# A change to a kernel

A Trainium2 kernel in raw Bass. Each change is traced through the code before it is run; then its result is given, and at the end why.

## The inputs

From the reference program:

~~~python
D_MODEL = 2048
BATCH = 1
SEQ = 256
DEPTH = 1
N_Q_HEADS = 16
N_KV_HEADS = 4
Q_GROUP = N_Q_HEADS // N_KV_HEADS
HEAD_DIM = 128
WINDOW = 128
BLOCK = 128
ATTN_WIDTH = N_Q_HEADS * HEAD_DIM
KV_WIDTH = N_KV_HEADS * HEAD_DIM
SSM_WIDTH = D_MODEL // 2
SSM_GROUP = 16
SSM_GROUPS = SSM_WIDTH // SSM_GROUP
SSM_STATE = 64
DT_MIN = 1e-3
DT_MAX = 1e-1
PEER_HEADS = 8
N_KEYS = 128
N_EXPERTS = N_KEYS * N_KEYS
PEER_QDIM = 256
PEER_HALF = PEER_QDIM // 2
PEER_TOPK = 16
PEER_TOKEN_BLOCK = 128
RMS_EPS = 1e-6
IN_WIDTH = ATTN_WIDTH + 2 * KV_WIDTH + SSM_WIDTH + 2 * D_MODEL
IN_SPLITS = (ATTN_WIDTH, ATTN_WIDTH + KV_WIDTH, ATTN_WIDTH + 2 * KV_WIDTH,
             ATTN_WIDTH + 2 * KV_WIDTH + SSM_WIDTH,
             ATTN_WIDTH + 2 * KV_WIDTH + SSM_WIDTH + D_MODEL)
DEPTH_2 = 2
GRID_W = 64
CTX_LEN = 256
Q_BLOCK = 128
ROPE_THETA = 10000.0
EPS = 1e-6
ALPHA = (2 * DEPTH_2) ** 0.25
BETA = (8 * DEPTH_2) ** -0.25
N_EVEN = (DEPTH_2 + 1) // 2
N_ODD = DEPTH_2 // 2
def setup_inputs(seed=0):
    out = dict(first_inputs(seed))
    for name, value in second_inputs(seed + 1).items():
        if name != "x":
            out[name + "_2"] = value
    return out
def setup_inputs(seed=0):
    import zlib
    import numpy as np
    out = dict(_drawn_inputs(seed))
    spreads = {}
    factors = {'mix_norm_g': 4.524,
     'q_norm_g': 8.0,
     'k_norm_g': 8.0,
     'attn_sink': 5.251,
     'ssm_a_re': 8.0,
     'ssm_b_re': 3.213,
     'ssm_b_im': 3.174,
     'ssm_c_re': 3.206,
     'ssm_c_im': 3.2,
     'ffn_norm_g': 3.051,
     'ctx_2': 8.0,
     'c_ctx_2': 4.546,
     'b_mod_2': 8.0,
     'a_q_norm_2': 8.0,
     'a_w_qb_2': 8.0,
     'a_kv_norm_2': 8.0,
     'a_w_kvb_2': 4.862,
     'c_w_in_2': 3.08,
     'c_q_norm_2': 8.0,
     'c_k_norm_2': 8.0,
     'c_w_out_2': 2.977}
    for name, (base, spread) in spreads.items():
        noise = np.random.default_rng([zlib.crc32(name.encode()), seed]).standard_normal(out[name].shape)
        drawn = base * np.exp(spread * noise) if base else spread * noise
        out[name] = __import__('jax').numpy.asarray(drawn.astype(out[name].dtype))
    for name, factor in factors.items():
        out[name] = (out[name] * factor).astype(out[name].dtype)
    return out
~~~

## The kernel

This version passes the check below. Parts that the changes do not touch are left out, as marked.

~~~python
from contextlib import ExitStack
import concourse.bass as bass
from concourse import mybir
import numpy as np
F32 = mybir.dt.float32
F32R = mybir.dt.float32r
U32 = mybir.dt.uint32
ALU = mybir.AluOpType
ACT = mybir.ActivationFunctionType
AX = mybir.AxisListType.X
P = 128
T = 256
D = 2048
KC = D // P
# ... lines 15 to 22 left out
ALPHA = float(4 ** 0.25)
# ... lines 24 to 37 left out
G0, N0, A0 = {}, {}, {}
# ... lines 39 to 58 left out
NVEC = (_v + 7) // 8 * 8
# ... lines 60 to 68 left out
class Tile:
    def __init__(self, phase, j, i=None, per=0, dper=None, acc=1, skip=0):
        self.i, self.gs = i, per
        self.ns = per if dper is None else dper
        g0 = G0[phase] + j + skip
        self.slot, self.g0 = g0 % RING, g0
        pat = MIXED.get(phase, [True])
        jd = sum(pat[t % len(pat)] for t in range(j + skip))
        self.n0 = N0[phase] + jd
        self.par = self.n0 % 2
        self.a0 = A0[phase] + (4 * jd if phase.startswith("mla") else jd)
    def loaded(self):
        return at(16 * (self.g0 // RING + 1), self.i, 16 * self.gs // RING)
    def done(self):
        return at(self.g0 + 1, self.i, self.gs)
    def bank(self):
        return self.a0 % 4
    def bank_free(self):
        return at(self.a0 // 4 + 1, self.i, self.ns // 4)
    def next(self):
        t = Tile.__new__(Tile)
        t.i, t.gs, t.ns, t.n0 = self.i, self.gs, self.ns, self.n0 + 1
        t.g0 = DENSE_AT[t.n0] if t.n0 < NDENSE else None
        t.slot = t.g0 % RING if t.g0 is not None else None
        t.par = t.n0 % 2
        return t
class Sig:
    def __init__(self, eng, sem):
        self.eng, self.sem, self.n, self.i, self.per, self.start = eng, sem, 0, None, 0, 0
    def inc(self, ins):
        ins.then_inc(self.sem, 1)
        self.n += 1
        return ins
    def now(self):
        return at(self.n, self.i, self.per)
    def link(self, ins):
        self.inc(ins)
        self.eng.wait_ge(self.sem, self.now())
class Loop:
# ... lines 108 to 115 left out
    def __exit__(self, *a):
        if a[0] is None:
            for s, per in self.sigs.items():
                assert s.n - s.start == per, (s.sem, s.n - s.start, per)
                s.n, s.i = s.start + per * self.times, None
        return self.f.__exit__(*a)
def build(nc, stream, vecs, consts, x_in, ctx_in, ssm_b, ssm_c, subkeys, out):
    es = ExitStack()
    with es:
# ... lines 125 to 127 left out
        def place(name, shape, dt, off):
            n = int(np.prod(shape[1:])) * 4
            assert base + off + n <= top, (name, off + n, top - base)
            mem[name] = nc.alloc_sbuf_tensor_at(name, shape, dt, offset=base + off)
            return mem[name]
        K = 1024
# ... lines 134 to 140 left out
        mods = place("mods", [P, 2, 48, 2], F32, o + 1792)
        Dd = (base + o + 1792 + 768 + 191) // 256 * 256 + 64 - base
# ... lines 143 to 157 left out
        cs = small[:, 32:64].rearrange("p (k s) -> p k s", s=2)
# ... lines 159 to 203 left out
        N2 = 2 * T
        xc = place("xc", [P, KC, T], F32, Dd + 16 * K)
        h2_hi = place("h2_hi", [P, KC, N2], F32R, Dd + 32 * K)
        h2_lo = place("h2_lo", [P, KC, N2], F32R, Dd + 64 * K)
        hm = place("hm", [P, KC, N2], F32, Dd + 96 * K)
        mx = place("mx", [P, KC, N2], F32, Dd + 96 * K)
        XX = place("XX", [P, KC, N2], F32, Dd)
        lat = place("lat", [P, 8, N2], F32, Dd)
        rk = place("rk", [P, N2], F32, Dd + 16 * K)
        CT = Dd + 18 * K
        lsq = place("lsq", [P, 2, N2], F32, CT)
        lrt = place("lrt", [P, 2, N2], F32, CT + 4 * K)
        cvc = place("cvc", [P, N2], F32, CT + 8 * K)
        cvu = place("cvu", [P, 2, T + 8], F32, CT + 10 * K)
        cva = place("cva", [P, N2], F32, CT)
        cvg = place("cvg", [P, N2], F32, CT + 2 * K)
        lh = place("lh", [P, 8, N2], F32R, Dd + 32 * K)
        ll = place("ll", [P, 8, N2], F32R, Dd + 48 * K)
        qn = place("qn", [P, 4, N2], F32, Dd + 64 * K)
        kn = place("kn", [P, 4, N2], F32, Dd + 72 * K)
        vn = place("vn", [P, 4, N2], F32, Dd + 80 * K)
        mrt = place("mrt", [P, 2, N2], F32, Dd + 88 * K)
        mst = place("mst", [P, 2, 16], F32, Dd + 92 * K)
# ... lines 227 to 235 stand in the diff
        csp = place("csp", [P, KC, 32], F32, Dd)
        mtmp = place("mtmp", [P, 512], F32, Dd + 2 * K)
        modf = mods[:].rearrange("p l m s -> p (l m s)")
        x_save = nc.dram_tensor("x_save", [P, KC, T], F32).ap()
        g_out = nc.dram_tensor("g_out", [8, P, 32, 64], F32).ap()
        def xt(a, n=1):
            return XX[:, a:a + n, T:N2]
# ... lines 243 to 247 left out
        def md(layer, part, k, seq):
            return mods[:, layer, 16 * part + k, seq:seq + 1]
        def mdd(layer, part, k, seq):
            return mods[:, layer, bass.ds(k + 16 * part, 1), seq]
        def V(name, c=0, n=1):
            a = VEC[name][0] + c
            return vec[:, a:a + n]
        def Vd(name, c):
            return vec[:, bass.ds(c + VEC[name][0], 1)]
        def C(name, a=0, b=None):
            s, n = CONST[name]
            return cst[:, s + a:s + (n if b is None else b)]
        banks = es.enter_context(nc.psum_tensor("banks", [P, 8, 512], F32))
        def bank(b, n=512, a=0):
            return banks[:, b, a:a + n]
        sems = {}
        def S(name):
            if name not in sems:
                sems[name] = es.enter_context(nc.semaphore(name))
            return sems[name]
# ... lines 268 to 270 left out
        acc_free = [S(f"acc_free{b}") for b in range(4)]
        HALF = BLK // 2
        def hi_split(act, t):
            if t.g0 is None:
                return
            act.wait_ge(tile_loaded[t.slot], t.loaded())
            if t.n0 >= 2:
                act.wait_ge(mm_done, at(DENSE_AT[t.n0 - 2] + 1, t.i, t.gs))
            for h in range(2):
                s = slice(h * HALF, (h + 1) * HALF)
                act.copy(w_hi[:, t.par, s], ring[:, t.slot, s]).then_inc(hi_done, 1)
        def lo_split(eng, t, h):
# ... lines 283 to 286 left out
            eng.tensor_tensor(w_lo[:, t.par, s], ring[:, t.slot, s], w_hi[:, t.par, s].bitcast(F32),
                              ALU.subtract).then_inc(lo_done[h], 1)
# ... lines 289 to 291 left out
        def dense(pe, t, xh, xl, n=T, b=None, before={}):
            if b is None:
                b = t.bank()
                pe.wait_ge(acc_free[b], t.bank_free())
            pe.wait_ge(lo_done[1], at(t.n0 + 1, t.i, t.ns))
            for k in range(BLK):
                if k in before:
                    before[k]()
                if k == HALF:
                    pe.wait_ge(lo_done[0], at(t.n0 + 1, t.i, t.ns))
                for w, x in ((w_hi, xh), (w_lo, xh), (w_hi, xl)):
                    m = pe.matmul(bank(b, n), w[:, t.par, k], x(k), start=(k == 0 and w is w_hi and x is xh),
                                  stop=(k == BLK - 1 and x is xl))
            m.then_inc(mm_done, 1)
# ... lines 306 to 311 left out
        def dense_slot(c0, v):
            return Tile("mix", MIX * c0 + mix_at(v, 0))
        def gate_banks(n):
            b = 2 * (n % 4)
            return banks[:, b:b + 2, :].rearrange("p b (t r) -> p (b t) r", r=P)
        def of_group(n, i, s):
# ... lines 318 to 323 stand in the diff
            for q in range(2):
                sp.dma_start(X[:, 8 * q:8 * q + 8], x_in[:, 8 * q:8 * q + 8]).then_inc(S(f"x_in{q}"), 16)
            for r in range(RING):
                sp.dma_start(ring[:, r], stream[r]).then_inc(tile_loaded[r], 16)
            with sp.Fori(1, NTILES // RING, 1) as i:
                for r in range(RING):
                    sp.wait_ge(mm_done, (i - 1) * RING + (r + 1))
                    sp.dma_start(ring[:, r], stream[i * RING + r]).then_inc(tile_loaded[r], 16)
# ... lines 332 to 337 stand in the diff
            act.dma_start(vec[:], vecs).then_inc(S("in_ready"), 16)
            act.dma_start(cst[:, 0:2 * P], consts[:, 0:2 * P]).then_inc(S("in_ready"), 16)
            act.dma_start(cst[:, 2 * P:], consts[:, 2 * P:]).then_inc(S("cst_in"), 16)
            def norm_square(r, q, n, dst):
                act.activation(dst, X[:, q:q + n], ACT.Square).then_inc(S("sq_ready"), 1)
            def norm_root(r, n):
                act.wait_ge(S("sum_done"), n + 4 * r)
                act.activation(rs[:, 0], bank(6, T), ACT.Sqrt, bias=V("eps"), scale=1.0 / D)\
                    .then_inc(S("root"), 1)
            def sqrt_table():
                act.activation(small[:, 8:9], V("eps"), ACT.Sqrt)
            act.wait_ge(S("in_ready"), 32)
            sqrt_table()
# ... lines 351 to 358 left out
            def split_hi(src, dst, ready, done, n=4, w=4, b0=0):
                for q in range(n):
                    if ready is not None:
                        act.wait_ge(ready, q + 1 + b0)
                    act.copy(dst[:, w * q:w * q + w], src[:, w * q:w * q + w]).then_inc(done, 1)
# ... lines 364 to 367 left out
            def tables(c0):
                act.wait_ge(S("phs_ready"), c0 + 1)
                act.activation(tab[c0 % 2][:], ph[:, 0:2], ACT.Sin, scale=TURN).then_inc(S("tab_ready"), 1)
            for j in range(8):
                hi_split(act, Tile("u", j).next())
                if j == 0:
                    act.activation(cs[:], V("cvec", 0, 32).rearrange("p (k s) -> p k s", s=2), ACT.Silu)\
                        .then_inc(S("cs_ready"), 1)
                    act.activation(s5w[:, 0], V("ssm_ls", 0, 64), ACT.Exp).then_inc(S("s5_act"), 1)
                if j == 2:
                    act.wait_ge(S("s5_dve"), 1)
                    act.activation(s5_r, s5w[:, 1], ACT.Exp).then_inc(S("s5_act"), 1)
                    act.activation(s5w[:, 6:8], s5w[:, 4:6], ACT.Sin, scale=TURN).then_inc(S("s5_act"), 1)
# ... lines 381 to 384 left out
            def mod_out(b):
                act.wait_ge(mm_done, Tile("mix", MIX * (b // 3) + mix_at((1, 4, 7)[b % 3], 1)).done())
                act.copy(mtmp[:], bank(7)).then_inc(S("mod_out"), 1)
            def mod_back(b):
                act.wait_ge(S("mod_turned"), b + 1)
                act.copy(modf[:, 8 * b:8 * b + 8], bank(7, 8)).then_inc(S("mod_read"), 1)
# ... lines 391 to 399 left out
            def gelu(c0):
                act.wait_ge(S("y_ready"), c0 + 1)
# ... lines 402 to 431 left out
            act.dma_start(C("nd"), consts[:, _nd:_nd + 512]).then_inc(S("back"), 16)
            gelu(7)
            def squares(g):
# ... lines 435 to 437 left out
                act.activation(sq5[:, 1:5], qku[:, 4 * g:4 * g + 4], ACT.Square).then_inc(S("sq5_ready"), 1)
# ... lines 439 to 461 left out
            def o_hi(q):
                act.wait_ge(S("o_ready"), 4 * q + 4)
                act.copy(h_hi[:, 4 * q:4 * q + 4], qku[:, 4 * q:4 * q + 4]).then_inc(S("o_hi_done"), 1)
            for h in range(HEADS):
# ... lines 466 to 470 left out
                act.activation(st[:, 6:8], st[:, 2:4], ACT.Exp, bias=V("sink", h)).then_inc(S("exp_done"), 1)
                hi_split(act, t.next())
                act.wait_ge(S("ptr_done"), h + 1)
                act.copy(prt[:], bank(6)).then_inc(S("prt_ready"), 1)
# ... lines 475 to 486 left out
            for j in range(KC):
                hi_split(act, Tile("attno", j).next())
                act.wait_ge(S("merged_ready"), j + 1)
                act.copy(m_hi[:, j], gates[:, j]).then_inc(S("m_hi_done"), 1)
# ... lines 491 to 533 left out
            act.sem_inc(S("acts_done"), 1)
            def gates_low(n, i=None, s=0):
# ... lines 536 to 538 left out
                for t in range(8):
                    act.activation(g_lo[:, n % 2, t], oh1[:, n % 2, t].bitcast(F32), ACT.Copy,
                                   scale=gp[:, 1, tokens(n, i, s, t, 1)].bitcast(F32))
                act.activation(g_hi[:, n % 2, 7], oh1[:, n % 2, 7].bitcast(F32), ACT.Copy,
                               scale=gp[:, 0, tokens(n, i, s, 7, 1)].bitcast(F32)).then_inc(S("g_lo_ready"), 1)
# ... lines 544 to 572 left out
            act.dma_start(C("rm"), consts[:, CONST["rm"][0]:CONST["rm"][0] + 1024]).then_inc(S("back"), 16)
            act.dma_start(C("rg"), consts[:, CONST["rg"][0]:CONST["rg"][0] + 512]).then_inc(S("back"), 16)
# ... lines 575 to 593 left out
            def mixer_in_hi(n, seqs):
                for q in range(4):
                    act.wait_ge(S("hm_ready"), q + 1 + 4 * n)
                    act.copy(h2_hi[:, 4 * q:4 * q + 4], hm[:, 4 * q:4 * q + 4]).then_inc(S("hm_hi"), 1)
# ... lines 598 to 601 left out
            for k in range(8):
                if k >= 2:
                    act.wait_ge(S("lsum_done"), k - 1)
                act.activation(lsq[:, k % 2], lat[:, k], ACT.Square).then_inc(S("lsq_ready"), 1)
# ... lines 606 to 610 left out
            with act.Fori(0, 8, 1) as i:
# ... lines 612 to 616 left out
                act.copy(cvc[:], bank(tc.bank())).then_inc(S("cvc_ready"), 1)
# ... lines 618 to 627 left out
            for q in range(4):
                act.copy(lh[:, 2 * q:2 * q + 2], lat[:, 2 * q:2 * q + 2]).then_inc(S("lh_done"), 1)
            def m_exp(n):
# ... lines 631 to 637 left out
                for b in range(2):
                    m_ = act.activation(msc[:, 2, b * T:(b + 1) * T], bank(6, T, b * T), ACT.Exp,
                                        bias=mst[:, n % 2, 2 + b:3 + b], accum_out=mst[:, n % 2, 6 + b:7 + b])
                m_.then_inc(S("mexp_done"), 1)
            def mx_high(q):
                if q == 2:
                    act.wait_ge(S("mpv_read"), 4)
                act.copy(h2_hi[:, 4 * q:4 * q + 4], mx[:, 4 * q:4 * q + 4]).then_inc(S("mx_hi"), 1)
            for hh in range(2):
# ... lines 647 to 660 left out
                for n in range(4 * hh, 4 * hh + 4):
                    act.wait_ge(S("mtr_done"), n + 1)
                    for b in range(2):
                        act.copy(mpt[:, b], bank(b)).then_inc(S("mpt_act"), 1)
# ... lines 665 to 668 left out
            def act_out(name, layer, n):
                act.wait_ge(S("mixed"), 1 + layer)
                src = mx if layer == 0 else q1
                for q in range(0 if layer else 3, 4):
                    act.copy(h2_hi[:, 4 * q:4 * q + 4, 0:n], src[:, 4 * q:4 * q + 4]).then_inc(S("mx_hi"), 1)
                if layer == 0:
                    act.wait_ge(S("x_saved"), 16)
                    act.dma_start(XX[:, :, 0:T], x_save).then_inc(S("xx_loaded"), 16)
# ... lines 677 to 703 stand in the diff
                act.activation(xt(0, 2), k1[:, j].rearrange("p (a t) -> p a t", a=2), ACT.Square)\
                    .then_inc(S("ksq_ready"), 1)
                act.wait_ge(S("ksum_done"), j + 1)
                act.activation(xt(2, 2), bank(4).rearrange("p (a t) -> p a t", a=2), ACT.Sqrt, bias=V("eps"),
                               scale=1.0 / P).then_inc(S("kroot"), 1)
            for j in range(4):
                hi_split(act, Tile("k1", j).next())
            for j in range(4):
                hi_split(act, Tile("v1", j).next())
                k_head_act(j)
            def q_square(h):
# ... lines 715 to 718 left out
                act.activation(head_slot(h, SQ), bank(t.bank(), T), ACT.Square).then_inc(S("qsq_ready"), 1)
# ... lines 720 to 737 left out
            hi_split(act, Tile("attn1", 0).next())
            gate_silu(0)
            for h in range(HEADS):
                for b in range(2):
                    act.wait_ge(S("h1max_ready"), 2 * h + b + 1)
                    act.activation(xt(2 * b, 2), bank(4 + b).rearrange("p (a t) -> p a t", a=2), ACT.Exp,
                                   bias=st[:, b:b + 1], accum_out=st[:, 4 + b:5 + b]).then_inc(S("h1exp_done"), 1)
                if h + 1 < HEADS:
                    hi_split(act, Tile("attn1", h + 1).next())
                    gate_silu(h + 1)
# ... lines 748 to 756 stand in the diff
                for q in range(2):
                    c = slice(4 * q, 4 * q + 4)
                    pool.wait_ge(S("h_hi_done"), 4 * r + q + 1)
                    pool.tensor_tensor(h_lo[:, c], ht[:, c], h_hi[:, c].bitcast(F32), ALU.subtract)\
                        .then_inc(S("h_pool"), 1)
            lo_split(pool, Tile("u", 0), 0)
            norm_lo(0)
# ... lines 764 to 825 left out
            for ph_ in ("up0", "down1", "up1"):
                with pool.Fori(0, 16, 1) as i:
# ... lines 828 to 831 left out
            with pool.Fori(0, 8, 1) as i:
                for j in range(4):
                    lo_split(pool, Tile("conv", j, i, 4).next(), 0)
            with pool.Fori(0, 2, 1) as i:
                for j in range(4):
                    lo_split(pool, Tile("agate", j, i, 4).next(), 0)
            for hh in range(2):
                for j in range(4 - hh):
                    lo_split(pool, Tile(f"mla{hh}", j).next(), 0)
# ... lines 841 to 846 stand in the diff
                with pool.Fori(0, cnt, 1) as i:
                    for j in range(4):
                        lo_split(pool, Tile(ph_, j, i, 4).next(), 0)
            for j in range(4):
                lo_split(pool, Tile("cout", 12 + j).next(), 0)
        @block.vector
        def _(dve):
            chain = Sig(dve, S("dve_chain"))
            for b in range(4):
                dve.sem_inc(acc_free[b], 1)
            dve.wait_ge(S("in_ready"), 32)
            chain.link(dve.tensor_scalar(small[:, 0:1], V("qg"), float(P) ** -0.5, None, ALU.mult))
            chain.link(dve.tensor_scalar(small[:, 9:10], V("cqn"), float(P) ** -0.5, None, ALU.mult))
# ... lines 860 to 863 left out
            def decay():
# ... lines 865 to 874 left out
                dve.tensor_tensor(W(5), W(9), W(8), ALU.subtract).then_inc(S("s5_dve"), 1)
# ... lines 876 to 945 left out
            for j in range(8):
# ... lines 947 to 953 left out
                if j == 1:
# ... lines 955 to 957 left out
                    dve.tensor_copy(csp[:, :, 0:2], cs[:]).then_inc(S("csp_ready"), 1)
# ... lines 959 to 965 left out
            dve.sem_inc(S("u_ready"), 1)
# ... lines 967 to 971 left out
            for tt in range(2):
                t = Tile("v", tt)
                dve.tensor_copy(v_tok[:, tt], bank(t.bank())).then_inc(acc_free[t.bank()], 1)
                dve.sem_inc(acc_free[Tile("v", 2 + tt).bank()], 1)
# ... lines 976 to 979 left out
            def demod(u):
# ... lines 981 to 987 left out
                dve.tensor_tensor(crossed, src, r[:, 1:2].to_broadcast([P, 2, T]), ALU.mult).then_inc(S("bu_free"), 1)
            def mix_add(u):
                dve.wait_ge(S("bu_free"), u + 1)
                dve.tensor_tensor(crossed[:, 1], td[:, 0], crossed[:, 1], ALU.add)
                dve.tensor_tensor(crossed[:, 0], td[:, 1], crossed[:, 0], ALU.subtract).then_inc(S("td_ready"), 1)
# ... lines 993 to 1196 left out
            def scale(n, i=None, s=0):
# ... lines 1198 to 1214 left out
            def up_dve(half):
                with Loop(dve, 16, {}) as i:
                    for j in range(4):
# ... lines 1218 to 1223 left out
                        dve.tensor_tensor(wp_lo[:, j % 2], ab[:, i * 4 + j], wp_hi[:, j % 2].bitcast(F32),
                                          ALU.subtract).then_inc(S("wp_ready"), 1)
# ... lines 1226 to 1233 left out
            for k in range(16):
# ... lines 1235 to 1237 left out
                dve.wait_ge(acc_free[t.bank()], t.bank_free() + 1)
# ... lines 1239 to 1248 left out
            def mixer_in(n, xs):
                for q in range(4):
                    for k in range(4 * q, 4 * q + 4):
                        for s_ in range(2):
                            m = dve.tensor_scalar(hm[:, k, s_ * T:(s_ + 1) * T], xs(k, s_), md(n, 1, k, s_),
                                                  md(n, 0, k, s_), ALU.mult, ALU.add)
                    m.then_inc(S("hm_ready"), 1)
                for q in range(4):
                    s_ = slice(4 * q, 4 * q + 4)
                    dve.wait_ge(S("hm_hi"), q + 1 + 4 * n)
                    dve.tensor_tensor(h2_lo[:, s_], hm[:, s_], h2_hi[:, s_].bitcast(F32), ALU.subtract)\
                        .then_inc(S("h2_ready"), 1)
            mixer_in(0, lambda k, s_: (X, xc)[s_][:, k])
            dve.wait_ge(S("x_saved"), 16)
            for j in range(9):
# ... lines 1264 to 1268 left out
                dve.sem_inc(S("lat_read"), 1)
# ... lines 1270 to 1283 left out
            dve.sem_inc(S("lat_normed"), 1)
            dve.sem_inc(S("cv_done"), 1)
            with Loop(dve, 8, {chain: 6}) as i:
# ... lines 1287 to 1294 left out
                dve.sem_inc(acc_free[tc.bank()], 1)
                dve.sem_inc(acc_free[tu.bank()], 1)
# ... lines 1297 to 1303 left out
                dve.sem_inc(acc_free[tb.bank()], 1)
                dve.wait_ge(S("cvg_ready"), at(1, i, 1))
                dve.sem_inc(acc_free[tg.bank()], 1)
                L(dve.tensor_tensor(mx[:, i], cva[:], cvg[:], ALU.mult))
                dve.sem_inc(S("cv_done"), 1)
# ... lines 1309 to 1311 left out
            for q in range(4):
                dve.wait_ge(S("lh_done"), q + 1)
                s_ = slice(2 * q, 2 * q + 2)
# ... lines 1315 to 1338 left out
            for hh in range(2):
# ... lines 1340 to 1347 left out
                if hh == 0:
                    for m in range(4):
                        dve.wait_ge(S("swap_done"), m + 2)
                        rotate(qr[:, m], bank(4 + m % 2), "rm", N2, N2, mrt[:, 0])
                        dve.sem_inc(S("qr_ready"), 1)
# ... lines 1353 to 1363 left out
            dve.sem_inc(S("mixed"), 1)
            def dve_out(name, layer, n):
                src = mx if layer == 0 else q1
                for q in range(4):
                    dve.wait_ge(S("mx_hi"), q + 1 + 4 * layer)
                    s_ = slice(4 * q, 4 * q + 4)
# ... lines 1370 to 1416 stand in the diff
                dve.wait_ge(mm_done, t.done())
                dve.tensor_copy(k1[:, j], bank(t.bank())).then_inc(acc_free[t.bank()], 1)
            def k_norm_dve(j):
                dve.wait_ge(S("kroot"), j + 1)
                L(dve.reciprocal(xt(4, 2), xt(2, 2)))
                dve.scalar_tensor_tensor(xt(6), k1[:, j, 0:T], V("ckn"), xt(4), ALU.mult, ALU.mult)\
                    .then_inc(S("kn_ready"), 1)
                L(dve.scalar_tensor_tensor(k1[:, j, T:N2], k1[:, j, T:N2], V("ckn"), xt(5), ALU.mult, ALU.mult))
                dve.wait_ge(S("kn_ready"), j + 1)
            def rope_dve(nrm, swapped, a, b, final):
                L(dve.tensor_tensor(a, swapped, C("rg", T, 2 * T), ALU.mult))
                L(dve.tensor_tensor(b, nrm, C("rg", 0, T), ALU.mult))
                return dve.tensor_tensor(final, a, b, ALU.add)
            def k_rope_dve(j):
                dve.wait_ge(S("kswap_done"), j + 1)
                rope_dve(xt(6), bank(5, T), xt(7), xt(8), k1[:, j, 0:T]).then_inc(S("k_done"), 1)
# ... lines 1433 to 1466 left out
            dve.sem_inc(S("h1_ready"), 1)
# ... lines 1468 to 1490 left out
            dve.sem_inc(S("mixed"), 1)
            dve_out("cout", 1, T)
        @block.tensor
        def _(pe):
# ... lines 1495 to 1503 left out
            for j in range(8):
                dense(pe, Tile("u", j), xh1, xl1, before={} if j else h_waits(0))
            def bu(u):
# ... lines 1507 to 1512 left out
                s_ = slice(32 * j, 32 * j + 32)
# ... lines 1514 to 1517 left out
            for j in range(4):
                t = Tile("v", j)
                wait_weights(pe, t)
                for tt in range(2):
                    o = Tile("v", tt)
                    if j == 0:
                        pe.wait_ge(acc_free[o.bank()], o.bank_free())
# ... lines 1525 to 1545 left out
            def ssm_out(u):
# ... lines 1547 to 1549 left out
                if v == 0 and c0:
                    pe.wait_ge(S("y_ready"), c0)
# ... lines 1552 to 1639 left out
            for j in range(KC):
                dense(pe, Tile("wout", j), xm_hi, xm_lo,
                      before={4 * n: m_wait(4 * n + 4) for n in range(4)} if j == 0 else {})
# ... lines 1643 to 1671 left out
            pe.sem_inc(S("gate_mm"), 2)
# ... lines 1673 to 1717 left out
            def xh2(k): return h2_hi[:, k]
            def xl2(k): return h2_lo[:, k]
            pe.wait_ge(S("h2_ready"), 4)
# ... lines 1721 to 1723 left out
            pe.matmul(bank(5), C("perm_m"), rk[:], start=True, stop=True).then_inc(S("swap_done"), 1)
# ... lines 1725 to 1734 left out
            def m_scores(n):
                hp = slice(64 * (n % 2), 64 * (n % 2) + 64)
                for b in range(4):
# ... lines 1738 to 1742 left out
                    mm = pe.matmul(o_, qr[hp, n // 2, qt], rk[hp, ks], start=False, stop=True)
                    if b != 2:
                        mm.then_inc(S("msc_done"), 1)
            def m_turn(n):
# ... lines 1747 to 1750 left out
                for kc in range(2):
                    for b in range(2):
                        mm = pe.transpose(bank(2, P, kc * T + b * P),
                                          msc[:, 2, b * T + kc * P:b * T + (kc + 1) * P], C("ident"))
                mm.then_inc(S("mtr_done"), 1)
            def m_values(n):
# ... lines 1757 to 1759 left out
                for kc in range(4):
                    if kc % 2 == 0:
                        pe.wait_ge(S("mpt_act"), 2 * n + kc // 2 + 1)
                    mm = pe.matmul(bank(3, T), vn[:, kc, v_], mpt[:, kc // 2, kc % 2 * T:(kc % 2 + 1) * T],
                                   start=(kc == 0), stop=(kc == 3))
                mm.then_inc(S("mpv_done"), 1)
                pe.wait_ge(S("mpt_dve"), n + 1)
                for kc in range(2):
                    mm = pe.matmul(bank(3, T, T), vn[:, 2 + kc, v_], mpt[:, 2, kc * T:(kc + 1) * T],
                                   start=(kc == 0), stop=(kc == 1))
                mm.then_inc(S("mpv_done"), 1)
            pe.wait_ge(S("ll_done"), 4)
            for hh in range(2):
                if hh:
                    pe.wait_ge(S("mpv_read"), 4)
                for j in range(4 - hh):
# ... lines 1776 to 1778 left out
                    for m in range(4):
                        a = t.a0 + m
                        pe.wait_ge(acc_free[a % 4], a // 4 + 1)
                        for kc in range(4):
                            for n, (w, x) in enumerate(((w_hi, lh), (w_lo, lh), (w_hi, ll))):
                                f = dict(start=(kc + n == 0), stop=(kc == 3 and n == 2))
                                if j == 2:
                                    mm = pe.matmul(bank(a % 4), x_tok(lh if n < 2 else ll, c0 + kc, m),
                                                   w[:, t.par, 4 * kc:4 * kc + 4], **f)
                                else:
                                    mm = pe.matmul(bank(a % 4), w[:, t.par, 4 * kc + m], x[:, c0 + kc], **f)
                    mm.then_inc(mm_done, 1)
# ... lines 1791 to 1794 left out
                if hh == 0:
                    for m in range(4):
                        if m >= 2:
                            pe.wait_ge(S("qr_ready"), m - 1)
                        pe.matmul(bank(4 + m % 2), C("perm_m"), qr[:, m], start=True, stop=True)\
# ... lines 1800 to 1803 left out
                    if n % 4 < 3:
                        m_scores(n + 1)
                    m_turn(n)
                    m_values(n)
            def pe_out(name, layer, n):
                if layer:
                    pe.wait_ge(S("mx_ready"), 8)
# ... lines 1811 to 1832 stand in the diff
                for tt in range(4):
                    o = Tile("v1", tt)
                    if j == 0:
                        pe.wait_ge(acc_free[o.bank()], o.bank_free())
                    for c in range(4):
                        for n, (x, w) in enumerate(((h2_hi, w_hi), (h2_hi, w_lo), (h2_lo, w_hi))):
                            m = pe.matmul(bank(o.bank()), x_tok(x, 4 * j + c, tt), w[:, t.par, 4 * c:4 * c + 4],
                                          start=(j + c + n == 0), stop=(j == 3 and c == 3 and n == 2))
                m.then_inc(mm_done, 1)
            def k_sum(j):
                pe.wait_ge(S("ksq_ready"), j + 1)
                pe.matmul(bank(4), C("ones"), xt(0, 2), start=True, stop=True).then_inc(S("ksum_done"), 1)
            def k_swap(j):
                pe.wait_ge(S("kn_ready"), j + 1)
                pe.matmul(bank(5, T), C("perm_g"), xt(6), start=True, stop=True).then_inc(S("kswap_done"), 1)
# ... lines 1848 to 1900 left out
def lay_out(inp):
# ... lines 1902 to 1945 left out
    V = np.zeros((P, NVEC), f)
# ... lines 1947 to 2029 left out
~~~

## The check

Each version is built for the chip and then run in the instruction-level simulator with its race detector on. The run must end, and the outputs must be finite and agree with the reference within bounds. A version can fail by a data race, a semaphore race, a deadlock, NaN or inf, wrong values, a read of memory that it has not written, or a refusal by the build. The simulator fills memory that was never written with NaN and refuses most reads of bytes that still belong to an earlier tile. The race detector takes semaphore waits and drains, with what follows from them, as order. Queue order serves between TensorE's matmuls and transposes, except in the row-tile case below; on another engine it does not order a compute instruction's write after an earlier compute instruction's read, whatever the distance. It also counts as data races, when nothing orders them, two engines on one PSUM bank and 32-partition quadrant, reads included; two matmuls from different row tiles of one tiling mode into one bank and quadrant; and two Pool instructions in which different Q7 cores both read or both write the same 16 partitions, the cores being counted from each operand's start partition. A wait on an engine's compute instruction covers its earlier compute instructions. Most reads of SBUF or PSUM bytes last written under another tensor's name are refused, padding included.

## Change 1, to the kernel above

~~~diff
--- before.py
+++ after.py
@@ -227,9 +227,11 @@
         qr = place("qr", [P, 4, N2], F32, Dd)
         msc = place("msc", [P, 3, N2], F32, Dd + 8 * K)
         mpt = place("mpt", [P, 3, N2], F32, CT)
+        acc = place("acc", [P, 2, N2], F32, Dd + 96 * K)
+        lns = place("lns", [P, 4, N2], F32, Dd + 100 * K)
         lnm = place("lnm", [P, N2], F32, Dd + 112 * K)
         lnr = place("lnr", [P, 2, N2], F32, Dd + 114 * K)
-        lns = place("lns", [P, 2, 4, N2], F32, Dd + 96 * K)
+        hmr = place("hmr", [P, 4, N2], F32, Dd + 118 * K)
         k1 = place("k1", [P, KVH, N2], F32, Dd + 96 * K)
         v1 = place("v1", [P, 4, N2], F32, Dd + 104 * K)
         q1 = place("q1", [P, HEADS, T], F32, Dd + 112 * K)
@@ -318,6 +320,7 @@
             return lambda c: at(n + c, i, s)
         def tokens(n, i, s, a=0, m=8):
             return slice(8 * n + a, 8 * n + a + m) if i is None else bass.ds(i * 8 * s + 8 * n + a, m)
+        CENTER = {5: (0, 1), 6: (2, 3), 7: (4, 5), 8: (6, 7), 9: (8, 9), **{k: (k,) for k in range(10, 16)}}
         block = es.enter_context(nc.Block())
         @block.sync
         def _(sp):
@@ -332,6 +335,10 @@
             for g in range(NTILES // RING * RING, NTILES):
                 sp.wait_ge(mm_done, g - RING + 1)
                 sp.dma_start(ring[:, g % RING], stream[g]).then_inc(tile_loaded[g % RING], 16)
+            for q in range(4):
+                sp.wait_ge(S("out_ready"), 4 * q + 4)
+                sp.dma_start(out[:, 4 * q:4 * q + 4], XX[:, 4 * q:4 * q + 4, 0:T]).then_inc(S("stored"), 16)
+            sp.wait_ge(S("stored"), 64)
         @block.scalar
         def _(act):
             chain = Sig(act, S("act_chain"))
@@ -677,27 +684,51 @@
                     act.dma_start(XX[:, :, T:N2], ctx_in).then_inc(S("xx_loaded"), 16)
                     act.wait_ge(S("xx_loaded"), 32)
                 for q in range(4):
-                    x = XX[:, 4 * q:4 * q + 4, 0:n]
-                    act.activation(x, x, ACT.Copy, scale=ALPHA).then_inc(S("xx_scaled"), 1)
-                with act.Fori(0, 4 if layer == 0 else 3, 1) as i:
-                    for j in range(4):
-                        hi_split(act, Tile(name, j, i, 4).next())
-                if layer:
-                    for j in range(4):
-                        hi_split(act, Tile(name, 12 + j).next())
-                act.wait_ge(S("ln_sum"), 1 + layer)
-                act.activation(lnm[:, 0:n], bank(6, n), ACT.Copy, scale=1.0 / D).then_inc(S("ln_mean"), 1)
-                for q in range(4):
-                    act.wait_ge(S("ln_cent"), q + 1 + 4 * layer)
-                    if q >= 2:
-                        act.wait_ge(S("ln_sqsum"), q - 1 + 4 * layer)
-                    act.activation(lns[:, q % 2, :, 0:n], XX[:, 4 * q:4 * q + 4, 0:n], ACT.Square)\
-                        .then_inc(S("ln_sq"), 1)
-                act.wait_ge(S("ln_sqsum"), 4 + 4 * layer)
-                act.activation(lnr[:, 0, 0:n], bank(7, n), ACT.Sqrt, bias=V("eps"), scale=1.0 / D)\
-                    .then_inc(S("ln_root"), 1)
+                    if layer == 0:
+                        x = XX[:, 4 * q:4 * q + 4, 0:n]
+                        m = act.activation(x, x, ACT.Copy, scale=ALPHA)
+                    else:
+                        for k in range(4 * q, 4 * q + 4):
+                            x = XX[:, k, 0:n]
+                            m = act.activation(x, x, ACT.Identity, bias=V("lnb", k), scale=V("lng", k))
+                    m.then_inc(S("xx_scaled"), 1)
+                def square(i):
+                    act.wait_ge(S("ln_cent"), 16 * layer + i + 1)
+                    if i >= 4:
+                        act.wait_ge(S("ln_sqadd"), 16 * layer + i - 3)
+                    act.activation(lns[:, i % 4, 0:n], XX[:, i, 0:n], ACT.Square).then_inc(S("ln_sq"), 1)
+                def mean(r, count):
+                    act.wait_ge(S("ln_sum"), 3 * layer + r + 1)
+                    act.activation(lnm[:, 0:n], bank(6, n), ACT.Copy, scale=1.0 / count).then_inc(S("ln_mean"), 1)
+                for k in range(16):
+                    hi_split(act, Tile(name, k).next())
+                    if k == 5:
+                        mean(0, 4 * P)
+                    for i in CENTER.get(k - 1, ()):
+                        square(i)
+                    if k == 14:
+                        sqrt_table()
+                square(15)
+                mean(1, D)
+                act.wait_ge(S("ln_acc"), 4 + 4 * layer)
+                act.activation(lnr[:, 0, 0:n], lnr[:, 0, 0:n], ACT.Sqrt, bias=V("eps")).then_inc(S("ln_root"), 1)
             act_out("aout", 0, N2)
-            mixer_in_hi(1, 2)
+            def next_in(k):
+                act.wait_ge(S("y_ready"), k + 1)
+                if k >= 4:
+                    act.wait_ge(S("h2_pool") if k % 2 == 0 else S("h2_ready"), (k - 4) // 2 + 1 + 4 * (k % 2))
+                for s_ in range(2):
+                    m = act.activation(hmr[:, k % 4, s_ * T:(s_ + 1) * T], XX[:, k, s_ * T:(s_ + 1) * T], ACT.Identity,
+                                       bias=md(1, 0, k, s_), scale=md(1, 1, k, s_))
+                chain.inc(m)
+            def next_hi(k):
+                act.wait_ge(chain.sem, k + 1)
+                act.copy(h2_hi[:, k], hmr[:, k % 4]).then_inc(S("hm_hi"), 1)
+            next_in(0)
+            for k in range(16):
+                if k < 15:
+                    next_in(k + 1)
+                next_hi(k)
             def k_head_act(j):
                 t = Tile("k1", j)
                 act.wait_ge(acc_free[t.bank()], t.a0 // 4 + 2)
@@ -748,9 +779,10 @@
                 act.wait_ge(S("h1tr_done"), h + 1)
                 act.copy(xt(4, 2), bank(6).rearrange("p (a t) -> p a t", a=2)).then_inc(S("h1pt_act"), 1)
             act_out("cout", 1, T)
-            act.wait_ge(S("out_ready"), 4)
-            act.dma_start(out, XX[:, :, 0:T]).then_inc(S("stored"), 16)
-            act.wait_ge(S("stored"), 16)
+            for k in range(16):
+                act.wait_ge(S("y_ready"), 16 + k + 1)
+                x = XX[:, k, 0:T]
+                act.activation(x, x, ACT.Identity, bias=V("lnb", 16 + k), scale=V("lng", 16 + k)).then_inc(S("out_ready"), 1)
         @block.gpsimd
         def _(pool):
             def norm_lo(r):
@@ -841,6 +873,10 @@
             with pool.Fori(0, 4, 1) as i:
                 for j in range(4):
                     lo_split(pool, Tile("aout", j, i, 4).next(), 0)
+            for k in range(0, 16, 2):
+                pool.wait_ge(S("hm_hi"), 4 + k + 1)
+                pool.tensor_tensor(h2_lo[:, k], hmr[:, k % 4], h2_hi[:, k].bitcast(F32), ALU.subtract)\
+                    .then_inc(S("h2_pool"), 1)
             for j in range(8):
                 lo_split(pool, Tile("k1", j).next(), 0)
             for ph_, cnt in (("q1", 4), ("attn1", 4), ("cout", 3)):
@@ -1370,47 +1406,86 @@
                     dve.tensor_tensor(h2_lo[:, s_, 0:n], src[:, s_], h2_hi[:, s_, 0:n].bitcast(F32), ALU.subtract)\
                         .then_inc(S("mx_ready"), 1)
                 dve.wait_ge(S("xx_scaled"), 4 + 4 * layer)
-                def step(j, i, k):
-                    t = Tile(name, j, i, 4)
+                def center(i):
+                    x = XX[:, i, 0:n]
+                    dve.tensor_tensor(x, x, lnm[:, 0:n], ALU.subtract).then_inc(S("ln_cent"), 1)
+                def add_centred(i):
+                    dve.wait_ge(S("ln_cent"), 16 * layer + i + 1)
+                    if i:
+                        L(dve.tensor_tensor(acc[:, 0, 0:n], XX[:, 0, 0:n] if i == 1 else acc[:, 0, 0:n], XX[:, i, 0:n],
+                                            ALU.add))
+                def add_square(i):
+                    dve.wait_ge(S("ln_sq"), 16 * layer + i + 1)
+                    if i == 0:
+                        return
+                    m = dve.tensor_tensor(acc[:, 1, 0:n], lns[:, 0, 0:n] if i == 1 else acc[:, 1, 0:n],
+                                          lns[:, i % 4, 0:n], ALU.add)
+                    if i == 1:
+                        dve.sem_inc(S("ln_sqadd"), 1)
+                    m.then_inc(S("ln_sqadd"), 1)
+                    dve.wait_ge(S("ln_sqadd"), 16 * layer + i + 1)
+                for k in range(16):
+                    t = Tile(name, k)
                     lo_split(dve, t.next(), 1)
                     dve.wait_ge(mm_done, t.done())
                     for s_ in range(n // T):
                         x = XX[:, k, s_ * T:(s_ + 1) * T]
-                        gcol = md(layer, 2, k, s_) if i is None else mdd(layer, 2, k, s_)
-                        m = dve.scalar_tensor_tensor(x, bank(t.bank(), T, s_ * T), gcol, x, ALU.mult, ALU.add)
+                        m = dve.scalar_tensor_tensor(x, bank(t.bank(), T, s_ * T), md(layer, 2, k, s_), x, ALU.mult, ALU.add)
                     m.then_inc(acc_free[t.bank()], 1)
-                with dve.Fori(0, 4 if layer == 0 else 3, 1) as i:
-                    for j in range(4):
-                        step(j, i, i * 4 + j)
-                if layer:
-                    for j in range(4):
-                        step(12 + j, None, 12 + j)
-                for b in range(4):
-                    e = A0[name] + 16 - 4 + b
-                    dve.wait_ge(acc_free[e % 4], e // 4 + 2)
-                dve.sem_inc(S("z_ready"), 1)
-                dve.wait_ge(S("ln_mean"), 1 + layer)
-                for q in range(4):
-                    x = XX[:, 4 * q:4 * q + 4, 0:n]
-                    dve.tensor_tensor(x, x, lnm[:, 0:n].unsqueeze(1).to_broadcast([P, 4, n]), ALU.subtract)\
-                        .then_inc(S("ln_cent"), 1)
+                    dve.wait_ge(acc_free[t.bank()], t.bank_free() + 1)
+                    if 0 < k < 4:
+                        L(dve.tensor_tensor(acc[:, 0, 0:n], XX[:, 0, 0:n] if k == 1 else acc[:, 0, 0:n], XX[:, k, 0:n],
+                                            ALU.add))
+                    if k == 3:
+                        dve.sem_inc(S("ln_acc"), 1)
+                    if k == 5:
+                        dve.wait_ge(S("ln_mean"), 2 * layer + 1)
+                    for i in CENTER.get(k, ()):
+                        center(i)
+                    for i in CENTER.get(k - 1, ()):
+                        add_square(i)
+                    for i in CENTER.get(k, ()):
+                        add_centred(i)
+                dve.sem_inc(S("ln_acc"), 1)
+                add_square(15)
+                dve.sem_inc(S("ln_acc"), 1)
+                dve.wait_ge(S("ln_mean"), 2 * layer + 2)
+                L(dve.tensor_tensor(lnr[:, 0, 0:n], lnm[:, 0:n], lnm[:, 0:n], ALU.mult))
+                dve.wait_ge(S("ln_sum"), 3 * layer + 3)
+                dve.scalar_tensor_tensor(lnr[:, 0, 0:n], bank(7, n), 1.0 / D, lnr[:, 0, 0:n], ALU.mult, ALU.subtract)\
+                    .then_inc(S("ln_acc"), 1)
                 dve.wait_ge(S("ln_root"), 1 + layer)
                 L(dve.reciprocal(lnr[:, 1, 0:n], lnr[:, 0, 0:n]))
-                for q in range(4):
-                    for k in range(4 * q, 4 * q + 4):
-                        x = XX[:, k, 0:n]
-                        m = dve.scalar_tensor_tensor(x, x, V("lng", 16 * layer + k), lnr[:, 1, 0:n], ALU.mult, ALU.mult)
-                    L(m)
-                    for k in range(4 * q, 4 * q + 4):
-                        x = XX[:, k, 0:n]
-                        m = dve.tensor_scalar(x, x, V("lnb", 16 * layer + k), None, ALU.add)
-                    if layer:
-                        m.then_inc(S("out_ready"), 1)
-                    else:
-                        L(m)
+                def shift(k):
+                    x = XX[:, k, 0:n]
+                    chain.inc(dve.tensor_tensor(x, x, lnm[:, 0:n], ALU.subtract))
+                    return chain.now()
+                def lo_odd(k):
+                    dve.wait_ge(S("hm_hi"), 4 + k + 1)
+                    dve.tensor_tensor(h2_lo[:, k], hmr[:, k % 4], h2_hi[:, k].bitcast(F32), ALU.subtract)\
+                        .then_inc(S("h2_ready"), 1)
+                ahead = shift(0)
+                for k in range(16):
+                    shifted = ahead
+                    if k < 15:
+                        ahead = shift(k + 1)
+                    dve.wait_ge(chain.sem, shifted)
+                    x = XX[:, k, 0:n]
+                    dve.tensor_tensor(x, x, lnr[:, 1, 0:n], ALU.mult).then_inc(S("y_ready"), 1)
+                    if layer == 0 and k >= 4 and k % 2 == 0:
+                        lo_odd(k - 3)
+                if layer == 0:
+                    lo_odd(13)
+                    lo_odd(15)
+            sc, sh = mods[:, 1, 16:32], mods[:, 1, 0:16]
+            both = lambda name: V(name, 0, 16).unsqueeze(2).to_broadcast([P, 16, 2])
+            L(dve.tensor_tensor(cs, sc, both("lnb"), ALU.mult))
+            L(dve.tensor_tensor(sh, sh, cs, ALU.add))
+            L(dve.tensor_tensor(sc, sc, both("lng"), ALU.mult))
+            for name in ("lng", "lnb"):
+                L(dve.tensor_scalar(V(name, 0, 16), V(name, 0, 16), ALPHA, None, ALU.mult))
             dve_out("aout", 0, N2)
-            mixer_in(1, lambda k, s_: XX[:, k, s_ * T:(s_ + 1) * T])
-            dve.wait_ge(S("h2_ready"), 8)
+            dve.wait_ge(S("h2_ready"), 12)
             for j in range(4):
                 t = Tile("k1", j)
                 lo_split(dve, t.next(), 1)
@@ -1811,22 +1886,23 @@
                 xh, xl = (lambda k: h2_hi[:, k, 0:n]), (lambda k: h2_lo[:, k, 0:n])
                 def x_wait(q):
                     return lambda: pe.wait_ge(S("mx_ready"), q + 1)
+                def acc_sum(r, b, a):
+                    pe.wait_ge(S("ln_acc"), 4 * layer + r + 1)
+                    pe.matmul(bank(b, n), C("ones"), acc[:, a, 0:n], start=True, stop=True).then_inc(S("ln_sum"), 1)
                 for j in range(16):
                     dense(pe, Tile(name, j), xh, xl, n,
                           before={4 * q: x_wait(q) for q in range(4)} if j + layer == 0 else {})
-                pe.wait_ge(S("z_ready"), 1 + layer)
-                for k in range(16):
-                    mm = pe.matmul(bank(6, n), C("ones"), XX[:, k, 0:n], start=(k == 0), stop=(k == 15))
-                mm.then_inc(S("ln_sum"), 1)
-                for q in range(4):
-                    pe.wait_ge(S("ln_sq"), q + 1 + 4 * layer)
-                    for k in range(4):
-                        mm = pe.matmul(bank(7, n), C("ones"), lns[:, q % 2, k, 0:n], start=(q + k == 0), stop=(q + k == 6))
-                    mm.then_inc(S("ln_sqsum"), 1)
+                    if j == 4:
+                        acc_sum(0, 6, 0)
+                pe.wait_ge(S("ln_mean"), 2 * layer + 1)
+                acc_sum(1, 6, 0)
+                acc_sum(2, 7, 1)
+            def next_wait(k):
+                sem, c = (S("h2_ready"), 4) if k % 2 else (S("h2_pool"), 0)
+                return lambda: pe.wait_ge(sem, c + k // 2 + 1)
             pe_out("aout", 0, N2)
-            pe.wait_ge(S("h2_ready"), 8)
             for j in range(4):
-                dense(pe, Tile("k1", j), xh2, xl2, N2)
+                dense(pe, Tile("k1", j), xh2, xl2, N2, before={} if j else {k: next_wait(k) for k in range(16)})
             def v1_tile(j):
                 t = Tile("v1", j)
                 wait_weights(pe, t)
~~~

### Trace

1. Hunks in order.
- Placements: `acc` at 96K, `lns` cut to `[P, 4, N2]` at 100K, `hmr` at 118K.
- `CENTER` maps a tile number to the chunks centred after it.
- SP stores `out` in four parts on `out_ready` and `stored`.
- `act_out`: the residual is rescaled (layer 1 through `lng`/`lnb`), squares are per chunk, there are two means, and the root follows `ln_acc`.
- `next_in`/`next_hi` replace `mixer_in_hi(1, 2)`. They use `y_ready`, `h2_pool`, `h2_ready`, the ACT chain and `hm_hi`.
- The ACT tail applies the affine after `y_ready` 16+k+1.
- Pool makes the even `h2_lo` chunks (`h2_pool`).
- `dve_out`: steps are unrolled, with `acc` sums, `ln_cent`, `ln_sqadd`, `ln_acc`, then `shift`, a multiply with `y_ready`, and the odd `h2_lo` chunks. `mods`, `lng` and `lnb` are folded first.
- PE: three one-matmul sums in banks 6 and 7, and `next_wait` for k1.

2. Space. `acc` takes 2·512·4 = 4 KiB (96–100K), `lns` 8 KiB (100–108K), `lnm` 112–114K, `lnr` 114–118K and `hmr` 8 KiB (118–126K). `hm` already reaches 128K, so `place` asserts nothing new. In layer 0 these bytes held `mx`. Does DVE write `acc` at k=1 while `mx` is still being read? PE waits for `mx_ready` 1 to 4 inside tile 0, and DVE waits `mm_done` for that tile, which covers both the `h2_hi` copies and the `h2_lo` subtractions. Closed by `dve.wait_ge(mm_done, t.done())`.

3. First mean. At k=1 DVE adds XX0 and XX1, and k=2 and 3 add on, each linked. `ln_acc` becomes 1. After tile 4 PE waits `4 * layer + r + 1` = 1, sums into bank 6 and sets `ln_sum` to 1. ACT at k=5 waits for 1, writes `lnm` and sets `ln_mean` to 1. DVE at k=5 waits for `2 * layer + 1` = 1. PE tile 5 and the ACT split of tile 6 depend on none of these, so no cycle appears. The chunk read at k=1 was completed by `dve.wait_ge(acc_free[t.bank()], t.bank_free() + 1)`, which stands in for the removed `z_ready` waits.

4. Squares. k=5 centres 0 and 1, and k=6 centres 2 and 3 then adds squares 0 and 1. For i=1 there are two increments of `ln_sqadd`, a bare `sem_inc` and the one on `m`. Can ACT square(4), waiting for 1, be released by the bare one while `m` still reads `lns[:, 0]`? square(4) also waits `ln_cent` 5, and center(4) is issued at k=7, after DVE waited `ln_sqadd` 2 at k=6. Ordered. square(5) waits 2 and square(15) waits 12. At i=15 the count is 16, and layer 1 starts from 16. The count agrees.

5. Closing sums. `ln_acc` per layer is k=3, after the loop, after add_square(15), and the variance instruction, making 4. PE waits 1, 2, 3 and ACT waits 4. Bank 6 is rewritten only after `ln_mean` 1, and bank 7 is read after `ln_sum` 3. The arithmetic is E[c²]−m² with `lnm` rewritten as the residual mean, and `shift` subtracts it. Consistent.

6. Folding. With x = lng·y + lnb, the layer 1 input is sc·lng·y + (sc·lnb + sh). The code forms `cs` = sc·lnb, adds it to `sh`, then multiplies `sc`, each linked. `lng` and `lnb` for 0..15 are scaled by ALPHA afterwards, which gives the ACT residual of layer 1. Correct.

7. `h2_ready` starts at 4 from `mixer_in(0)`. The odd chunks add 8, so 12, matching `dve.wait_ge(S("h2_ready"), 12)`. `next_wait(15)` asks for 4+7+1 = 12. `hm_hi` starts at 4, and the waits use 4+k+1. Those two account for earlier use. Does `y_ready`?

8. `next_in(k)` waits `act.wait_ge(S("y_ready"), k + 1)`, so it assumes a start of 0. `S(name)` returns the same semaphore for the same name. The earlier SSM code has `def gelu(c0): act.wait_ge(S("y_ready"), c0 + 1)` and a call `gelu(7)` on ACT, so ACT itself has already seen `y_ready` ≥ 8. PE's `pe.wait_ge(S("y_ready"), c0)` shows the same semaphore. No printed line clears it. The incrementing lines of the SSM part are left out, but `gelu(7)` cannot pass with fewer than 8.

9. First trip in layer 0: ACT issues the Sqrt with `ln_root`, then `next_in(0)` waits for `y_ready` 1, already met. It reads `XX[:, 0, ...]`. DVE meanwhile waits for `ln_root`, takes the reciprocal, issues `shift(0)` (write of XX0) and then the multiply (write of XX0). Does anything else on ACT order its read after these? For k < 4 there is no other wait in `next_in`; `next_hi(0)` waits only on ACT's own chain. So the ACT read of XX0 and the DVE writes of XX0 are unordered. `next_in(1)` has the same hole. For k=4 the `h2_pool` wait reaches Pool's chunk 0, which depends on ACT alone, so it brings no DVE order either.

10. At k=8 the wait is 9, which DVE's first multiply can meet, far from chunk 8. The final affine in layer 1 waits `16 + k + 1` while the count then starts from at least 24, so k=0..7 pass at once and the ACT in-place write of XX collides with the DVE `shift` and multiply. The fault repeats there.

11. ACT chain: `act.wait_ge(chain.sem, k + 1)` is absolute as well. Whether that chain was used earlier stands in left-out lines, so nothing rests on it.

12. Could it hang instead? Early satisfaction only releases waits, and the DVE and Pool counts still arrive. The values would be wrong too, since ACT reads un-normalised chunks, but the detector meets the unordered accesses first. The forecast is a data race on `XX[:, 0]` between ACT's `next_in(0)` and DVE's `shift(0)` and multiply, certain on any schedule because the leftover count is at least 8.

Verdict before the run: it fails with a data race (chance of passing: 4 in 100).

### Result

The version failed with a data race.

~~~text
RaceCondition: Single-core race (core 0)
WRITE(XX_111) without proper synchronization with prior op READ(XX_111) which is Activation instruction #1840, but this WRITE is only synchronized with Activation instructions through #1839.
Prior Instruction I-2809 : ACT Activation wait:S[y_ready]>=1 out=[dt.float32@hmr_134_set:[[2048, 128], [1, 256]]] in=[dt.float32@XX_111_set:[[8192, 128], [1, 256]], dt.float32@mods_55_set+96:[[192, 128], [1, 1]], dt.float32@mods_55_set+128:[[192, 128], [1, 1]], 0] func=ActivationFunctionType.Identity 
Current Instruction I-9048 : DVE TensorTensor wait:S[dve_chain]>=726 out=[dt.float32@XX_111_set:[[8192, 128], [1, 512]]] in=[dt.float32@XX_111_set:[[8192, 128], [1, 512]], dt.float32@lnm_132_set:[[512, 128], [1, 512]]] op=AluOpType.subtract  update:S[dve_chain]++1
~~~

## Trying a fix

Step 9 found this: I-2809, `next_in(0)` waiting `y_ready` ≥ 1, races with I-9048, `shift(0)`, on `XX_111`. The normalised chunks need an unused semaphore in both layers. The absolute `act_chain` wait of step 11 likely has the same fault, so it gets a base.

~~~diff
--- before.py
+++ after.py
@@ -714,6 +714,7 @@
                 act.activation(lnr[:, 0, 0:n], lnr[:, 0, 0:n], ACT.Sqrt, bias=V("eps")).then_inc(S("ln_root"), 1)
             act_out("aout", 0, N2)
+            chain_base = chain.n
             def next_in(k):
-                act.wait_ge(S("y_ready"), k + 1)
+                act.wait_ge(S("ln_y_ready"), k + 1)
                 if k >= 4:
                     act.wait_ge(S("h2_pool") if k % 2 == 0 else S("h2_ready"), (k - 4) // 2 + 1 + 4 * (k % 2))
@@ -723,5 +724,5 @@
                 chain.inc(m)
             def next_hi(k):
-                act.wait_ge(chain.sem, k + 1)
+                act.wait_ge(chain.sem, chain_base + k + 1)
                 act.copy(h2_hi[:, k], hmr[:, k % 4]).then_inc(S("hm_hi"), 1)
             next_in(0)
@@ -781,5 +782,5 @@
             act_out("cout", 1, T)
             for k in range(16):
-                act.wait_ge(S("y_ready"), 16 + k + 1)
+                act.wait_ge(S("ln_y_ready"), 16 + k + 1)
                 x = XX[:, k, 0:T]
                 act.activation(x, x, ACT.Identity, bias=V("lnb", 16 + k), scale=V("lng", 16 + k)).then_inc(S("out_ready"), 1)
@@ -1472,5 +1473,5 @@
                     dve.wait_ge(chain.sem, shifted)
                     x = XX[:, k, 0:n]
-                    dve.tensor_tensor(x, x, lnr[:, 1, 0:n], ALU.mult).then_inc(S("y_ready"), 1)
+                    dve.tensor_tensor(x, x, lnr[:, 1, 0:n], ALU.mult).then_inc(S("ln_y_ready"), 1)
                     if layer == 0 and k >= 4 and k % 2 == 0:
                         lo_odd(k - 3)
~~~

The fresh semaphore starts at 0 and gains 16 in each layer, so waits k + 1 and 16 + k + 1 each name the multiply of chunk k. The base makes `next_hi` wait for its own `hmr` slot whatever the chain counted before. One more semaphore is allocated. The remaining risk is a second fault behind the first, such as the paired increments of `ln_sqadd` or a left-out use of a buffer. Chance of passing: 80 in 100.

The patched version passed the check.

The run confirms that the shared `y_ready` count was the fault; the patched version was not run on a chip. `ln_y_ready` cures both `next_in` and the last ACT loop, and it gives up no overlap or part of the change. The `chain_base` hunk is a guess at left-out uses of `act_chain` and was not tested alone, so that fault is not proven; were the count 0 there, the hunk would change nothing.

## Why change 1 failed

The code gives the deciding rule: `S(name)` returns one semaphore per name, and an absolute wait must count all earlier increments of that semaphore that nothing has cleared.

Before the change, ACT did not read `XX` for the next layer's input. `mixer_in(1, ...)` read it on DVE, and ACT copied `hm` after `hm_ready`, whose waits carried `4 * n`. The store of `out` waited for `out_ready`, which only the final additions raised. By the same code a chip would be harmed, since ACT can read chunks before they are normalised (not run).

The trace in hindsight. Step 8 decided it: `gelu(7)` bounds the left-out increments from below, so nothing rested on unseen lines. Step 9 then named the exact pair. Step 3 is false in one point: PE's tile 5 stands in program order behind `acc_sum(0, 6, 0)`, so it does depend on `ln_acc` 1. DVE raises that at k=3, which needs nothing from tile 5, so there is still no cycle. Step 10 is loose on chunk 8: `next_in(7)` stands before `next_in(8)` on ACT and waits for `h2_ready` 6, which `lo_odd(3)` raises after DVE has issued the multiply of chunk 6. DVE is therefore not far from chunk 8 by then, but `shift(8)` and the multiply of chunk 8 are still unordered with the read. Step 10's second fault, the last ACT loop waiting 17 to 24 against a count of at least 24, is absent from the patched version. Step 11 left the absolute ACT chain waits open on left-out lines. The patched version adds `chain_base` to them, and its pass does not show whether they were at fault.

To carry over. When a change adds increments and absolute waits under a semaphore name, search the whole kernel for earlier uses of that name; then take a fresh name or add the earlier final count to each new wait value.
